# A change to a kernel

A Trainium2 kernel in raw Bass. Each change is traced through the code before it is run; then its result is given, and at the end why.

## The inputs

From the reference program:

~~~python
D_MODEL = 1024
BATCH = 1
SEQ = 1024
DEPTH = 2
DEC_BATCH = 1
DEC_SEQ = 64
PAST_LEN = 512
CHUNK = 64
WIDTH_A = 512
WIDTH_B = 512
MIX_WIDTH = WIDTH_A + WIDTH_B
SSM_GROUP_CH = 16
SSM_GROUPS = WIDTH_A // SSM_GROUP_CH
SSM_STATE = 64
POOL_WINDOWS = (2, 4, 8, 16)
POOL_GROUPS = len(POOL_WINDOWS)
POOL_GROUP_CH = WIDTH_B // POOL_GROUPS
POOL_HIST = max(POOL_WINDOWS) - 1
D_FF = 4 * D_MODEL
RMS_EPS = 1e-5
DT_MIN = 1e-3
DT_MAX = 1e-1
kernel_name = "s5_pool_hybrid_stream_step"
_drawn_inputs = setup_inputs
def setup_inputs(seed: int = 0) -> dict:
    key = jax.random.key(seed)
    ks = jax.random.split(key, 24)
    f32 = jnp.float32
    nrm = lambda k, s, sc: jax.random.normal(k, s, f32) * sc
    n_idx = jnp.arange(SSM_STATE, dtype=f32)
    lam_re = -0.5 + 0.01 * jax.random.normal(ks[5], (DEPTH, SSM_GROUPS, SSM_STATE), f32)
    lam_im = math.pi * n_idx[None, None, :] + 0.01 * jax.random.normal(ks[6], (DEPTH, SSM_GROUPS, SSM_STATE), f32)
    log_dt = jax.random.uniform(ks[7], (DEPTH, SSM_GROUPS), f32, math.log(DT_MIN), math.log(DT_MAX))
    return {
        "x_prompt": nrm(ks[0], (BATCH, SEQ, D_MODEL), 1.0),
        "x_sample": nrm(ks[1], (DEC_BATCH, DEC_SEQ, D_MODEL), 1.0),
        "state_ssm_re": nrm(ks[2], (DEPTH, DEC_BATCH, SSM_GROUPS, SSM_STATE), 0.1),
        "state_ssm_im": nrm(ks[3], (DEPTH, DEC_BATCH, SSM_GROUPS, SSM_STATE), 0.1),
        "state_pool": nrm(ks[4], (DEPTH, DEC_BATCH, POOL_HIST, WIDTH_B), 1.0),
        "g_mix": 1.0 + nrm(ks[8], (DEPTH, D_MODEL), 0.02),
        "g_ffn": 1.0 + nrm(ks[9], (DEPTH, D_MODEL), 0.02),
        "w_in": nrm(ks[10], (DEPTH, D_MODEL, MIX_WIDTH), D_MODEL ** -0.5),
        "ssm_lambda_re": lam_re,
        "ssm_lambda_im": lam_im,
        "ssm_log_dt": log_dt,
        "ssm_b_re": nrm(ks[11], (DEPTH, SSM_GROUPS, SSM_STATE, SSM_GROUP_CH), (2 * SSM_GROUP_CH) ** -0.5),
        "ssm_b_im": nrm(ks[12], (DEPTH, SSM_GROUPS, SSM_STATE, SSM_GROUP_CH), (2 * SSM_GROUP_CH) ** -0.5),
        "ssm_c_re": nrm(ks[13], (DEPTH, SSM_GROUPS, SSM_GROUP_CH, SSM_STATE), (2 * SSM_STATE) ** -0.5),
        "ssm_c_im": nrm(ks[14], (DEPTH, SSM_GROUPS, SSM_GROUP_CH, SSM_STATE), (2 * SSM_STATE) ** -0.5),
        "ssm_d": nrm(ks[15], (DEPTH, WIDTH_A), 1.0),
        "w_glu": nrm(ks[16], (DEPTH, WIDTH_A, WIDTH_A), WIDTH_A ** -0.5),
        "w_pool": nrm(ks[17], (DEPTH, POOL_GROUPS, POOL_GROUP_CH, POOL_GROUP_CH), POOL_GROUP_CH ** -0.5),
        "pool_scale": 1.0 + nrm(ks[18], (DEPTH, WIDTH_B), 0.05),
        "w_out": nrm(ks[19], (DEPTH, MIX_WIDTH, D_MODEL), MIX_WIDTH ** -0.5),
        "w_ff1": nrm(ks[20], (DEPTH, D_MODEL, D_FF), D_MODEL ** -0.5),
        "w_ff2": nrm(ks[21], (DEPTH, D_FF, D_MODEL), D_FF ** -0.5),
        "g_final": 1.0 + nrm(ks[22], (D_MODEL,), 0.02),
    }
def setup_inputs(seed=0):
    import zlib
    import numpy as np
    out = dict(_drawn_inputs(seed))
    spreads = {}
    factors = {'ssm_lambda_re': 3.14, 'ssm_c_re': 3.127, 'ssm_c_im': 3.169, 'g_final': 2.815}
    for name, (base, spread) in spreads.items():
        noise = np.random.default_rng([zlib.crc32(name.encode()), seed]).standard_normal(out[name].shape)
        drawn = base * np.exp(spread * noise) if base else spread * noise
        out[name] = __import__('jax').numpy.asarray(drawn.astype(out[name].dtype))
    for name, factor in factors.items():
        out[name] = (out[name] * factor).astype(out[name].dtype)
    return out
~~~

## The kernel

This version passes the check below. Parts that the changes do not touch are left out, as marked.

~~~python
from contextlib import ExitStack
import numpy as np
import concourse.bass as bass
from concourse import mybir
F32 = mybir.dt.float32
F32R = mybir.dt.float32r
ALU = mybir.AluOpType
ACT = mybir.ActivationFunctionType
P = 128
DM = 1024
LAYERS = 2
SEQ, DSEQ = 1024, 64
BLK = 8
JP, JS = SEQ // BLK, DSEQ // BLK
J = JP + JS
JW = J + 1
T = BLK * J
KD = DM // P
KA = 4
DFF = 4 * DM
GROUPS, CH, ST = 32, 16, 64
GP = GROUPS // 2
EPS = 1e-5
CHUNKS = ((0, 3), (3, 6), (6, 8))
WIDE = 3 * J
B_WIN, B_WOB, B_GLU, B_WOA, B_FF = 0, 8, 12, 14, 18
FFC = DFF // P // KD
NC = 2 * FFC
NB = B_FF + 2 * KD * FFC
T_WIN, T_POOL, T_WOB, T_GLU, T_WOA, T_FF = 0, 8, 12, 20, 24, 32
NT = T_FF + NC * (KA + KD)
NM = 17
C_LRE, C_LIM, C_LDT = 0, 16, 32
C_M = 48
C_BRE = C_M + NM * GP
C_BIM, C_CRE, C_CIM = C_BRE + 256, C_BRE + 512, C_BRE + 768
C_ID = C_BRE + 1024
C_HIST = C_ID + 128
C_RC = C_HIST + 64
NPP = C_RC + 64
L_FFN, L_NEXT, L_SCALE, NLP = 0, 8, 16, 20
D_D, D_INIT, ND = 0, 32, 64
TWO_PI = 6.283185307179586
C1 = 6.28125
# ... lines 45 to 50 stand in the diff
        order.extend(("sum", phase, c) for c in range(3))
    def turns(l, q):
        order.extend(("turn", l, q, ri) for ri in range(2))
    def kernels(l, q):
# ... lines 55 to 68 stand in the diff
        kernels(1, q)
    sums(2)
    for q in range(4):
        drives(1, q)
    sums(3)
    sums(4)
    return {name: n for n, name in enumerate(order)}
def hybrid_trunk(nc, x_in, w_blocks, w_pool, prep_in, gain0, layer_in, dstate_in,
                 y_out, pool_out, ssm_out):
    x_hist = nc.dram_tensor("x_kept", (KD, P, T), F32, kind="Internal").ap()
# ... lines 79 to 82 left out
    cy_dram = nc.dram_tensor("cy_dram", (LAYERS, P, GP, 2, P), F32, kind="Internal").ap()
    k_dram = nc.dram_tensor("k_dram", (LAYERS, CH, GROUPS, 240), F32, kind="Internal").ap()
    SM = small_numbers()
    with ExitStack() as ctx:
# ... lines 87 to 91 left out
        def sem(name):
            return ctx.enter_context(nc.semaphore(name))
# ... lines 94 to 103 left out
        H = KD * T
# ... lines 105 to 108 left out
        cy = at("carry_weights", 2 * H, [P, GP, 2, P])
        kin = at("intra_weights", 2 * H + 4096, [P, GROUPS, P])
# ... lines 111 to 167 left out
        A = R + 6144
        rms = at("rms", A, [P, T])
        late = at("dve_products_late", A, [P, 4, 4 * J])
        tr = at("work_r", A + 1088, [P, T])
        ts = at("work_s", A + 2176, [P, T])
        S = A + 3264
        ones = at("ones", S, [P, P])
# ... lines 175 to 177 left out
        eps_col = at("epsilon", S + 176, [P, 1])
        dd = at("d_and_init", S + 184, [P, ND])
        prep_of = [Prep(l) for l in range(LAYERS)]
        ps = [ctx.enter_context(nc.psum_tensor(f"tile{i}", [P, 3, 512], F32)) for i in range(2)]
# ... lines 182 to 185 left out
        tile_done = sem("tile_done")
        tile_free = sem("tile_free")
        small_done = sem("small_done")
        small_free = sem("small_free")
        carry_done = sem("carry_done")
        carry_free = sem("carry_free")
# ... lines 192 to 198 stand in the diff
        x_kept = sem("x_kept_s")
        rstd = sem("rstd")
        ones_set = sem("ones_set")
        dve = sem("dve_step")
        pp_in = sem("pp_in")
        dd_in = sem("dd_in")
        lp_in = sem("lp_in")
        ph_in = sem("ph_in")
        wp_in = sem("wp_in")
        angles_made = sem("angles_made")
        tables_made = sem("tables_made")
# ... lines 210 to 218 left out
        cy_out = sem("cy_out")
        k_out = sem("k_out")
        zero_set = sem("zero_set")
        k_zero = sem("k_zero")
# ... lines 223 to 225 left out
        hist_out_s = sem("hist_out_s")
        diff_made = sem("diff_made")
        ybh_made = sem("ybh_made")
        x_back = [sem(f"x_back{i}") for i in range(KD)]
        cy_in = sem("cy_in")
        kin_in = sem("kin_in")
        scan_v = sem("scan_v")
        st_v = sem("st_v")
        fin_out = sem("fin_out")
# ... lines 235 to 249 left out
        def halves(tile, flat, also=()):
# ... lines 251 to 271 left out
        def _(sp):
            def fetch(b):
                l, n = divmod(b, NB)
                if b > 1:
                    sp.wait_ge(wlo_made, b - 1)
                cc, n = divmod(n - B_FF, 8)
                if cc < 0 or n < KA:
                    src = w_blocks[b if cc < 0 else l * NB + B_FF + 16 * (cc // 2) + KA * (cc % 2) + n]
                    sp.dma_start(raw[:, b % 2, :], src).then_inc(raw_landed[b % 2], 16)
                else:
                    m = l * NB + B_FF + 16 * (cc // 2) + KD + 2 * (n - KA)
                    cols = slice(512 * (cc % 2), 512 * (cc % 2) + 512)
                    sp.dma_start(raw[:, b % 2, :].rearrange("p (a n) -> p a n", a=2),
                                 w_blocks[m:m + 2, :, cols].rearrange("a p n -> p a n")
                                 ).then_inc(raw_landed[b % 2], 16)
            def store_u(l, q):
                sp.wait_ge(tile_free, l * NT + q + 1 + 2)
                sp.dma_start(ua_dram[q * P:(q + 1) * P].rearrange("a t j -> a (t j)"),
                             (tr, ts)[q % 2][:, :]).then_inc(ua_out, 16)
            def turn_u(l, q):
                sp.wait_ge(ua_out, 16 * (KA * l + q + 1))
                for tau in range(BLK):
                    sp.dma_start(ublk[CH * tau:CH * tau + CH, 8 * q:8 * q + 8, :],
# ... lines 295 to 305 stand in the diff
                for b in range(2, B_FF + 2):
                    if 4 <= b < 8:
                        store_u(l, b - 4)
                    fetch(LB + b)
                    if b == 3:
                        sp.wait_ge(h_made, l * 16 + 8)
                        sp.dma_start(lp[:, :], layer_in[l]).then_inc(lp_in, 16)
                        sp.dma_start(ph[:, :], prep_in[l, :, C_HIST:NPP]).then_inc(ph_in, 16)
                        if l:
                            sp.wait_ge(x_kept, 16 * KD)
# ... lines 316 to 339 stand in the diff
                            sp.dma_start(ya[:, q, :], ya_dram[q * P:(q + 1) * P].rearrange("a t j -> a (t j)")
                                         ).then_inc(ya_in[q], 16)
                for b in range(B_FF + 2, NB + 2):
                    if LB + b < LAYERS * NB:
                        fetch(LB + b)
                    if l == 0 and b == B_FF + 2:
                        sp.wait_ge(zlo_made, KA)
                        sp.wait_ge(st_v, 4)
                        load_prep(1)
                    if l == 0 and b == B_FF + 8 * 6:
                        sp.wait_ge(rot_out, 16)
                        sp.wait_ge(bt_out, 64)
                        sp.wait_ge(cy_out, 256)
                        sp.wait_ge(k_out, 256)
                        sp.dma_start(rot[:, :, :, :, :].rearrange("p h i g j -> p (h i g j)"), rot_dram).then_inc(rot_in, 16)
                        sp.dma_start(bt_all[:, :, :, :], bt_dram).then_inc(bt_in, 16)
        @block.tensor
        def _(pe):
            def products(tile, slot, col, k, xh, xl, first, last):
                for n, (wt, xt) in enumerate(((whi, xh), (whi, xl), (wlo, xh))):
                    lhs = wt[:, slot, col * P:(col + 1) * P]
                    for c, (a, b) in enumerate(CHUNKS):
                        mm = pe.matmul(ps[tile][:, c, 0:(b - a) * J], lhs, xt[:, k, a * J:b * J],
                                       start=(first and n == 0), stop=(last and n == 2))
                return mm
            def product(tile, slot, col0, n_k, xh, xl, ready=None, backwards=False):
                order = list(range(n_k))[::-1] if backwards else list(range(n_k))
                for k in order:
                    if ready:
                        ready(k)
                    mm = products(tile, slot, col0 + k, k, xh, xl, k == order[0], k == order[-1])
                mm.then_inc(tile_done, 1)
            def tile_at(n):
                pe.wait_ge(tile_free, n + 1)
            def block_at(b):
                pe.wait_ge(wlo_made, b + 1)
            def small_at(n):
                pe.wait_ge(small_free, n + 1)
                return sm[n % 2]
# ... lines 379 to 387 stand in the diff
                for ri in range(2):
                    out = small_at(SM["turn", l, q, ri])
                    for g in range(4):
                        mm = pe.transpose(out[:, g * P:(g + 1) * P],
                                          d.xq[:, ri, g, :, :].rearrange("p t c -> p (t c)"),
                                          d.pp[:, C_ID:C_ID + P])
                    mm.then_inc(small_done, 1)
            def kernels(l, q):
                d = prep_of[l]
                pe.wait_ge(y_quart, l * 4 + q + 1)
                for gl in range(2):
                    out = small_at(SM["kernel", l, q, gl])
                    rows = slice(ST * gl, ST * gl + ST)
                    for g in range(4):
                        for ri, b in enumerate((d.bbr, d.bbi)):
                            mm = pe.matmul(out[0:CH, g * P:(g + 1) * P], b[rows, 4 * q + g, :],
                                           d.yq[rows, ri, g, 0:BLK, :].rearrange("p t c -> p (t c)"),
                                           start=(ri == 0), stop=(ri == 1))
                    mm.then_inc(small_done, 1)
            def drives(l, q):
                pe.wait_ge(ublk_in[q], 16 * BLK * (l + 1))
                if l == 0:
                    pe.wait_ge(small_free, SM["turn", 0, q, 1] + 1 + 2)
                elif q == 0:
                    pe.wait_ge(bt_in, 16)
                for g in range(4):
# ... lines 414 to 416 left out
                    for gl in range(2):
                        for ri in range(2):
                            mm = pe.matmul(out[ST * gl:ST * gl + ST, ri * J:(ri + 1) * J],
                                           bt[:, ri, ST * gl:ST * gl + ST],
                                           ublk[:, 2 * (4 * q + g) + gl, :], start=True, stop=True)
                    mm.then_inc(small_done, 1)
            pe.wait_ge(ones_set, 1)
            for l in range(LAYERS):
                LB, LT = l * NB, l * NT
                for t in range(KD):
                    tile_at(LT + t)
                    block_at(LB + t)
# ... lines 429 to 447 stand in the diff
                for i in range(KA):
                    k = KA - 1 - i
                    tile_at(LT + T_POOL + i)
                    pe.wait_ge(diff_made, l * KA + i + 1)
                    for c, (a, b) in enumerate(CHUNKS):
                        out = ps[i % 2][:, c, 0:(b - a) * J].rearrange("p (t j) -> p t j", j=J)
                        pe.matmul(out[:, :, 0:JP], wp[:, k, :], ub[:, k, a:b, 2:2 + JP], start=True, stop=True)
                        mm = pe.matmul(out[:, :, JP:J], wp[:, k, :], ub[:, k, a:b, JP + 4:J + 4],
                                       start=True, stop=True)
                    mm.then_inc(tile_done, 1)
# ... lines 458 to 462 left out
                def wob(n):
                    half_tile(B_WOB, T_WOB, n, ybh, ybl, None if n else
                              lambda k: pe.wait_ge(tile_free, LT + T_POOL + KA - k + 2), True)
                def carry(q):
                    if q == 0:
                        pe.wait_ge(small_free, SM["drive", l, GP - 1] + 1 + 2)
                        if l == 0:
                            pe.wait_ge(small_free, SM["kernel", 0, 3, 1] + 1 + 2)
                        pe.wait_ge(kin_in, 16 * BLK * (l + 1))
                        pe.wait_ge(cy_in, 16 * (l + 1))
                    pe.wait_ge(st_v, l * 4 + q + 1)
                    for u in range(4 * q, 4 * q + 4):
# ... lines 475 to 478 left out
                        for i in range(2):
# ... lines 480 to 483 left out
                            mm = pe.matmul(out, cy[rows, g, 1, :], w[rows, g, 1, 0:J], start=False, stop=True)
                        mm.then_inc(carry_done, 1)
# ... lines 486 to 513 left out
                for cc in range(NC):
# ... lines 515 to 538 left out
                    for m in range(2):
                        products((n + m) % 2, 0, KA * m + KA - 1, KA - 1, ghi, glo, False, True).then_inc(tile_done, 1)
                    for m in range(2, KD):
# ... lines 542 to 545 left out
                        if l == 0 and m == 3 and cc in PREP_CHUNKS:
                            kernels(1, PREP_CHUNKS[cc])
            for c in range(3):
                sum_part(4, c)
        @block.scalar
        def _(act):
            act.sem_inc(small_free, 2)
# ... lines 553 to 555 left out
            def ahead(b, last_tile):
                if b < LAYERS * NB:
                    act.wait_ge(tile_done, last_tile + 1)
# ... lines 559 to 565 stand in the diff
                    act.activation(hhi[:, m, :], x[:, m, :], ACT.Copy, scale=gain[:, m:m + 1]).then_inc(hhi_made, 1)
# ... lines 567 to 572 stand in the diff
                    act.activation(rms[:, a * J:b * J], sm[n % 2][:, 0:(b - a) * J], ACT.Sqrt,
                                   scale=1.0 / DM, bias=eps_col[:, :]).then_inc(small_free, 1)
            def turns(l, q):
                d = prep_of[l]
                if l == 0 and q:
                    act.wait_ge(small_done, SM["drive", 0, 4 * q - 1] + 1)
# ... lines 579 to 583 left out
                for ri in range(2):
                    n = SM["turn", l, q, ri]
                    act.wait_ge(small_done, n + 1)
                    act.activation(d.bt[:, :, ri, :], sm[n % 2][:, :].rearrange("p (g n) -> p g n", n=P),
                                   ACT.Copy).then_inc(small_free, 1)
            def kernels(l, q):
                d = prep_of[l]
                if l * 4 + q:
                    act.wait_ge(k_out, 32 * (l * 4 + q))
                if l == 0 and q == 0:
                    act.wait_ge(ua_out, 16 * KA)
                for gl in range(2):
                    n = SM["kernel", l, q, gl]
                    act.wait_ge(small_done, n + 1)
                    act.activation(d.kst[:, gl, :, :], sm[n % 2][0:CH, :].rearrange("p (g n) -> p g n", n=P),
                                   ACT.Copy).then_inc(small_free, 1)
            def drives(l, q):
                for g in range(4 * q, 4 * q + 4):
                    n = SM["drive", l, g]
                    act.wait_ge(small_done, n + 1)
                    act.activation(w[:, g, :, 0:J], sm[n % 2][:, 0:2 * J].rearrange("p (r j) -> p r j", j=J),
# ... lines 605 to 611 stand in the diff
                act.wait_ge(angles_made, l + 1)
                act.activation(d.mag[:, :, :], d.mag[:, :, :], ACT.Exp).then_inc(prep_a, 1)
                act.activation(d.s[:, :, :], d.r[:, :, :], ACT.Sin).then_inc(prep_a, 1)
# ... lines 615 to 633 stand in the diff
                LB, LT = l * NB, l * NT
                for t in range(KD):
                    ahead(LB + t + 2, LT + t)
                    if t == 0:
                        roots(2 * l)
                    if l == 0:
                        if 3 <= t < 7:
# ... lines 641 to 648 stand in the diff
                act.dma_start(pool_out[l], hist[:, :, :, :, :].rearrange("p k t n j -> p (k t n j)")
                              ).then_inc(hist_out_s, 16)
                act.wait_ge(lp_in, 16 * (l + 1))
                for i in range(KA):
                    k = KA - 1 - i
                    act.wait_ge(tile_done, LT + T_POOL + i + 1)
                    for pt_, out in halves(ps[i % 2], ybh[:, k, :]):
                        ins = act.activation(out, pt_, ACT.Copy, scale=lp[:, L_SCALE + k:L_SCALE + k + 1])
                    ins.then_inc(ybh_made, 1)
                def wob_ahead(i):
                    ahead(LB + B_WOB + i + 2, LT + T_WOB + 2 * i + 1)
                def carried(q):
# ... lines 661 to 666 left out
                    for tau in range(BLK):
                        act.dma_start(ya_dram[q * P:(q + 1) * P, tau, :].rearrange("(g c) j -> c g j", c=CH),
                                      ublk[CH * tau:CH * tau + CH, 8 * q:8 * q + 8, :]).then_inc(ya_out[q], 16)
# ... lines 670 to 695 left out
                for m in range(KA):
                    act.wait_ge(tile_done, LT + T_GLU + m + 1)
# ... lines 698 to 702 left out
                    act.wait_ge(tile_free, LT + T_GLU + m + 1 + 2)
                    act.activation(yah[:, m, :], ya[:, m, :], ACT.Copy).then_inc(yah_made, 1)
                for m in range(KD):
                    act.wait_ge(tile_free, LT + T_WOA + m + 1 + 2)
# ... lines 707 to 710 left out
                for cc in range(NC):
                    for m in range(KA):
                        n = ff1_tile(l, cc, m)
                        act.wait_ge(tile_free, n + 1 + 2)
                        act.activation(ghi[:, m, :], tr[:, :], ACT.Square).then_inc(ghi_made, 1)
# ... lines 716 to 723 left out
                    for m in range(KD):
                        n = ff2_tile(l, cc, m)
                        if cc == NC - 1:
                            act.wait_ge(tile_free, n + 1 + 2)
# ... lines 728 to 740 left out
            act.wait_ge(hist_out_s, 16 * LAYERS)
            act.wait_ge(fin_out, 16 * LAYERS)
        @block.vector
        def _(v):
            step = Steps(v, dve)
            v.sem_inc(tile_free, 2)
# ... lines 747 to 756 left out
            def low_h(m, n, gain):
                v.wait_ge(hhi_made, n + 1)
                v.scalar_tensor_tensor(hlo[:, m, :], x[:, m, :], gain[:, m:m + 1], f32(hhi[:, m, :]),
# ... lines 760 to 766 stand in the diff
                return ap.unsqueeze(1).broadcast_to([P, n, GP])
            def angles(l):
                d = prep_of[l]
                lre, lim = d.pp[:, C_LRE:C_LRE + GP], d.pp[:, C_LIM:C_LIM + GP]
                ms = d.pp[:, C_M:C_M + NM * GP].rearrange("p (m g) -> p m g", g=GP)
                v.wait_ge(prep_a, l * 4 + 1)
                tt(d.q[:, 1, :], lre, d.q[:, 0, :], ALU.mult)
                tt(d.q[:, 2, :], lim, d.q[:, 0, :], ALU.mult)
                step.wait()
                tt(d.mag[:, :, :], ms, over(d.q[:, 1, :], NM), ALU.mult)
                tt(d.th[:, :, :], ms, over(d.q[:, 2, :], NM), ALU.mult)
                step.wait()
                step(v.tensor_scalar(d.k[:, :, :], d.th[:, :, :], 1.0 / TWO_PI, MAGIC, ALU.mult, ALU.add))
                step.wait()
                step(v.tensor_scalar(d.k[:, :, :], d.k[:, :, :], MAGIC, None, ALU.subtract))
                step.wait()
                step(v.scalar_tensor_tensor(d.r[:, :, :], d.k[:, :, :], -C1, d.th[:, :, :], ALU.mult, ALU.add))
                step.wait()
                step(v.scalar_tensor_tensor(d.r[:, :, :], d.k[:, :, :], -C2, d.r[:, :, :], ALU.mult, ALU.add))
                step.wait()
                step(v.scalar_tensor_tensor(d.r[:, :, :], d.k[:, :, :], -C3, d.r[:, :, :], ALU.mult, ALU.add))
                step.wait()
                v.tensor_scalar(d.r[:, :, :], d.r[:, :, :], 3.1415925, -3.1415925, ALU.min,
                                ALU.max).then_inc(angles_made, 1)
            def discretised(l):
# ... lines 792 to 797 stand in the diff
                step.wait()
                tt(d.pwr[:, :, :], d.mag[:, :, :], d.th[:, :, :], ALU.mult)
                tt(d.pwi[:, :, :], d.mag[:, :, :], d.s[:, :, :], ALU.mult)
                step(v.tensor_copy(rmag[:, :], d.mag[:, NM - 1, :]))
                step(v.tensor_copy(d.phase[:, 0, :], d.th[:, NM - 1, :]))
                step(v.tensor_copy(d.phase[:, 1, :], d.s[:, NM - 1, :]))
# ... lines 804 to 850 left out
            def rotations(l, piece):
# ... lines 852 to 874 left out
            def drive_weights(l, q):
                d = prep_of[l]
                if q:
                    v.wait_ge(small_done, SM["turn", l, q - 1, 1] + 1)
                if l and q == 0:
                    v.wait_ge(rot_out, 16)
                pr, pi = (t[:, 0:BLK, 4 * q:4 * q + 4].rearrange("p m g -> p g m").unsqueeze(3)
                          .broadcast_to([P, 4, BLK, CH]) for t in (d.pwr, d.pwi))
                br, bi = (t[:, 4 * q:4 * q + 4, :].unsqueeze(2).broadcast_to([P, 4, BLK, CH]) for t in (d.bbr, d.bbi))
                t0, t1 = (d.pt[:, i, 0:512].rearrange("p (g m c) -> p g m c", m=BLK, c=CH) for i in range(2))
                step.wait()
                tt(t0, pr, br, ALU.mult)
                tt(t1, pi, bi, ALU.mult)
                step.wait()
                tt(d.xq[:, 0, :, :, :], t0, t1, ALU.subtract)
                step.wait()
                tt(t0, pr, bi, ALU.mult)
                tt(t1, pi, br, ALU.mult)
                step.wait()
                v.tensor_tensor(d.xq[:, 1, :, :, :], t0, t1, ALU.add).then_inc(x_quart, 1)
                v.wait_ge(x_quart, l * 4 + q + 1)
            def carry_weights(l, q):
                d = prep_of[l]
                if q:
                    v.wait_ge(small_done, SM["kernel", l, q - 1, 1] + 1)
                    v.wait_ge(cy_out, 32 * (l * 4 + q))
                cr = d.pp[:, C_CRE:C_CRE + 256].rearrange("p (g c) -> p g c", c=CH)
                ci = d.pp[:, C_CIM:C_CIM + 256].rearrange("p (g c) -> p g c", c=CH)
                pr, pi = (t[:, BLK:2 * BLK + 1, 4 * q:4 * q + 4].rearrange("p m g -> p g m").unsqueeze(3)
                          .broadcast_to([P, 4, BLK + 1, CH]) for t in (d.pwr, d.pwi))
                t0, t1 = (d.pt[:, i, :].rearrange("p (g m c) -> p g m c", m=BLK + 1, c=CH) for i in range(2))
                ab = [[t[:, 4 * q:4 * q + 4, :].unsqueeze(2).broadcast_to([P, 4, BLK + 1, CH]) for t in pair]
                      for pair in ((cr, ci), (d.nci, cr))]
                step.wait()
                tt(t0, pr, ab[0][0], ALU.mult)
                tt(t1, pi, ab[0][1], ALU.mult)
                step.wait()
                tt(d.yq[:, 0, :, :, :], t0, t1, ALU.subtract)
                step.wait()
                tt(t0, pr, ab[1][0], ALU.mult)
                tt(t1, pi, ab[1][1], ALU.mult)
                step.wait()
                v.tensor_tensor(d.yq[:, 1, :, :, :], t0, t1, ALU.subtract).then_inc(y_quart, 1)
                v.wait_ge(y_quart, l * 4 + q + 1)
            def fix_kernel(l, q):
                d = prep_of[l]
                diag = d.diag[:, :].rearrange("p (g c) -> p g c", c=CH)
                eye = d.pp[0:CH, C_ID:C_ID + CH].unsqueeze(1).broadcast_to([CH, 8, CH])
                of = dd[0:CH, D_D + 8 * q:D_D + 8 * q + 8].unsqueeze(2).broadcast_to([CH, 8, CH])
                if q == 0:
                    v.wait_ge(dd_in, 16 * (l + 1))
                step.wait()
                tt(diag, eye, of, ALU.mult)
                step.wait()
                v.wait_ge(small_free, SM["kernel", l, q, 1] + 1 + 2)
                lag0 = d.kst[:, :, :, 0:CH].rearrange("p a g c -> p g a c")
                v.tensor_tensor(lag0, lag0, diag.rearrange("p (g a) c -> p g a c", a=2),
                                ALU.add).then_inc(k_fixed, 1)
# ... lines 933 to 969 left out
            def pre(l, q, tmp=scratch):
                v.wait_ge(small_free, SM["drive", l, 4 * q + 3] + 1 + 2)
                if l and q == 0:
                    v.wait_ge(rot_in, 16)
                if l == 0 and q % 2 == 0:
                    v.wait_ge(rot_made, q // 2 + 1)
                turned(q, -1, 0, tmp)
            def scan(l, q):
                if q == 0:
                    v.wait_ge(dd_in, 16 * (l + 1))
                step.wait()
                for g in range(4 * q, 4 * q + 4):
                    for ri in range(2):
                        step(v.tensor_tensor_scan(w[:, g, ri, 0:JP], rmag[:, g:g + 1].to_broadcast([P, JP]),
                                                  w[:, g, ri, 0:JP], 0.0, ALU.mult, ALU.add))
                        step(v.tensor_tensor_scan(w[:, g, ri, JP:J], rmag[:, g:g + 1].to_broadcast([P, JS]),
                                                  w[:, g, ri, JP:J], dd[:, D_INIT + ri * GP + g:D_INIT + ri * GP + g + 1],
                                                  ALU.mult, ALU.add))
            def post(l, q, tmp=late):
# ... lines 989 to 991 left out
                for s, j in enumerate((JP, J)):
# ... lines 993 to 997 left out
                v.wait_ge(st_v, l * 4 + q + 1)
                step.wait()
# ... lines 1000 to 1020 stand in the diff
                    v.wait_ge(tile_done, LT + t + 1)
                    if t >= 2:
                        v.wait_ge(ua_out, 16 * (KA * l + t - 1))
                    for pt_, out, r in halves(ps[t % 2], (tr, ts)[t % 2][:, :], (rms[:, :],)):
                        ins = v.tensor_tensor(out, pt_, r, ALU.mult)
                    ins.then_inc(tile_free, 1)
                    split_lo(LB + t + 2)
                def win_b(t):
                    k = KD - 1 - t
                    v.wait_ge(tile_done, LT + t + 1)
                    if l == 0 and t == KD - 1:
                        v.wait_ge(small_done, SM["turn", 0, 3, 1] + 1)
                    step(v.memset(ub[:, k, :, 0:2], 0.0))
                    if t == KA:
                        v.wait_ge(ph_in, 16 * (l + 1))
                    step(v.tensor_copy(ub[:, k, :, JP + 2:JP + 4],
                                       ph[:, 16 * k:16 * k + 16].rearrange("p (t j) -> p t j", j=2)))
                    for ch, (a, b) in (((0, 2), (0, 6)), ((2, 3), (6, 8))):
                        nt = (b - a) // (ch[1] - ch[0])
                        src = ps[t % 2][:, ch[0]:ch[1], 0:nt * J].rearrange("p c (t j) -> p c t j", j=J)
                        r = rms[:, a * J:b * J].rearrange("p (c t j) -> p c t j", t=nt, j=J)
                        dst = ub[:, k, a:b, :].rearrange("p (c t) j -> p c t j", t=nt)
                        for f, g in ((slice(0, JP), slice(2, JP + 2)), (slice(JP, J), slice(JP + 4, J + 4))):
                            ins = v.tensor_tensor(dst[:, :, :, g], src[:, :, :, f], r[:, :, :, f], ALU.mult)
                    ins.then_inc(tile_free, 1)
                    v.wait_ge(tile_free, LT + t + 1 + 2)
                    for n, e in ((0, JP), (1, J + 2)):
                        ins = v.tensor_copy(hist[:, k, :, n, :], ub[:, k, :, e:e + 2])
                    ins.then_inc(hist_made, 1)
                    split_lo(LB + t + 2)
                def y_b(i):
# ... lines 1052 to 1056 left out
                    ins.then_inc(tile_free, 1)
                def add_to_x(n, m):
                    v.wait_ge(tile_done, n + 1)
                    for pt_, xt in halves(ps[n % 2], x[:, m, :]):
                        ins = v.tensor_tensor(xt, pt_, xt, ALU.add)
                    ins.then_inc(tile_free, 1)
                def wob(m):
                    v.wait_ge(x_back[m], 16 * (l + 1))
                    add_to_x(LT + T_WOB + m, m)
                    if m % 2 and m < 7:
                        split_lo(LB + B_WOB + m // 2 + 2)
# ... lines 1068 to 1074 stand in the diff
                    drive_weights(0, 0)
                    win_a(2)
# ... lines 1077 to 1106 stand in the diff
                    pre(0, 2, late)
                    scan(0, 2)
                    wob(1)
                    post(0, 2)
                    wob(2)
                    pre(0, 3, late)
                    scan(0, 3)
# ... lines 1114 to 1154 left out
                for m in range(KA):
                    v.wait_ge(sig_made, l * KA + m + 1)
                    v.tensor_tensor(ya[:, m, :], ya[:, m, :], (tr, ts)[m % 2][:, :], ALU.mult).then_inc(tile_free, 1)
# ... lines 1158 to 1167 left out
                for cc in range(NC):
                    for m in range(KA):
                        n = ff1_tile(l, cc, m)
                        v.wait_ge(tile_done, n + 1)
                        for pt_, out, r in halves(ps[n % 2], tr[:, :], (rms[:, :],)):
                            ins = v.scalar_tensor_tensor(out, pt_, 0.0, r, ALU.max, ALU.mult)
                        ins.then_inc(tile_free, 1)
                        v.wait_ge(tile_free, n + 1 + 2)
                        v.tensor_tensor(ts[:, :], tr[:, :], tr[:, :], ALU.mult).then_inc(sq_v, 1)
# ... lines 1177 to 1180 left out
                        v.tensor_tensor(glo[:, m, :], ts[:, :], f32(ghi[:, m, :]), ALU.subtract).then_inc(hid_made, 1)
# ... lines 1182 to 1193 left out
                    for m in range(KD):
# ... lines 1195 to 1198 left out
                        if l == 0 and m == 6 and cc in PREP_CHUNKS:
                            fix_kernel(1, PREP_CHUNKS[cc])
# ... lines 1201 to 1203 left out
            for m in range(KD):
                v.scalar_tensor_tensor(x[:, m, :], x[:, m, :], lp[:, L_NEXT + m:L_NEXT + m + 1], rms[:, :],
                                       ALU.mult, ALU.mult).then_inc(y_made, 1)
        @block.gpsimd
# ... lines 1208 to 1221 stand in the diff
                pool.dma_start(rot_dram, prep_of[1].rot[:, :, :, :, :].rearrange("p h i g j -> p (h i g j)")
                               ).then_inc(rot_out, 16)
            def drive_weights_out(q):
                pool.wait_ge(small_free, SM["turn", 1, q, 1] + 1 + 2)
                pool.dma_start(bt_dram[:, 4 * q:4 * q + 4, :, :], prep_of[1].bt[:, :, :, :]).then_inc(bt_out, 16)
            def carry_weights_out(l, q):
                pool.wait_ge(y_quart, l * 4 + q + 1)
                for ri in range(2):
                    pool.dma_start(cy_dram[l, :, 4 * q:4 * q + 4, ri, :],
                                   prep_of[l].yq[:, ri, :, 1:BLK + 1, :].rearrange("p g m c -> p g (m c)")
                                   ).then_inc(cy_out, 16)
            def kernels_out(l, q):
                pool.wait_ge(k_fixed, l * 4 + q + 1)
# ... lines 1235 to 1240 stand in the diff
            pool.wait_ge(zero_set, 1)
# ... lines 1242 to 1254 stand in the diff
                drive_weights_out(q)
# ... lines 1256 to 1262 stand in the diff
    d = xp.shape[-1]
    a = np.concatenate([xp.reshape(JP, BLK, d), xs.reshape(JS, BLK, d)], axis=0)
    return np.ascontiguousarray(a.transpose(2, 1, 0)).reshape(d // P, P, T)
# ... lines 1266 to 1269 left out
def kernel(**inputs):
# ... lines 1271 to 1274 left out
    x_in = _frames(a["x_prompt"][0], a["x_sample"][0])
# ... lines 1276 to 1332 left out
~~~

## The check

Each version is built for the chip and then run in the instruction-level simulator with its race detector on. The run must end, and the outputs must be finite and agree with the reference within bounds. A version can fail by a data race, a semaphore race, a deadlock, NaN or inf, wrong values, a read of memory that it has not written, or a refusal by the build. The simulator fills memory that was never written with NaN and refuses most reads of bytes that still belong to an earlier tile.

## Change 1, to the kernel above

~~~diff
--- before.py
+++ after.py
@@ -45,6 +45,7 @@
 C2 = 0.00193500518798828125
 C3 = TWO_PI - C1 - C2
 MAGIC = 12582912.0
+KERNEL_AFTER = {3: 0, 4: 1, 6: 2, 7: 3}
 def small_numbers():
     order = []
     def sums(phase):
@@ -55,14 +56,13 @@
         order.extend(("kernel", l, q, gl) for gl in range(2))
     def drives(l, q):
         order.extend(("drive", l, 4 * q + g) for g in range(4))
-    sums(0)
     for t in range(2, 8):
         if 3 <= t < 7:
             drives(0, t - 3)
         if t < 6:
             turns(0, t - 2)
-        if t >= 4:
-            kernels(0, t - 4)
+        if t in KERNEL_AFTER:
+            kernels(0, KERNEL_AFTER[t])
     sums(1)
     for q in range(4):
         turns(1, q)
@@ -192,7 +192,8 @@
         const_in = sem("const_in")
         x_in_s = [sem(f"x_in{i}") for i in range(KD)]
         sq_made = sem("sq_made")
-        first_sq = sem("first_sq")
+        sq_summed = sem("sq_summed")
+        roots_made = sem("roots_made")
         sq_added = sem("sq_added")
         hhi_made = sem("hhi_made")
         h_made = sem("h_made")
@@ -295,11 +296,12 @@
                                  ua_dram[q * P:(q + 1) * P, tau, :].rearrange("(g c) j -> c g j", c=CH)
                                  ).then_inc(ublk_in[q], 16)
             def load_prep(l):
-                sp.dma_start(prep_of[l].pp[:, :], prep_in[l, :, 0:C_HIST]).then_inc(pp_in, 16)
+                sp.dma_start(prep_of[l].pp[:, 0:C_BRE], prep_in[l, :, 0:C_BRE]).then_inc(pp_in, 16)
+                sp.dma_start(prep_of[l].pp[:, C_BRE:], prep_in[l, :, C_BRE:C_HIST]).then_inc(pp_in, 16)
                 sp.dma_start(dd[:, :], dstate_in[l]).then_inc(dd_in, 16)
             sp.dma_start(g0[:, :], gain0).then_inc(const_in, 16)
+            load_prep(0)
             fetch(0)
-            load_prep(0)
             fetch(1)
             for l in range(LAYERS):
                 LB, LT = l * NB, l * NT
@@ -316,24 +318,6 @@
                         sp.dma_start(wp[:, :, :].rearrange("p k d -> p (k d)"), w_pool[l]).then_inc(wp_in, 16)
                     if 4 <= b < 8:
                         turn_u(l, b - 4)
-                    if b == B_WOB + 2:
-                        sp.wait_ge(tile_done, LT + KD)
-                        sp.wait_ge(cy_out, 128 * (l + 1))
-                        sp.dma_start(cy[:, :, :, :], cy_dram[l]).then_inc(cy_in, 16)
-                        sp.wait_ge(k_out, 128 * (l + 1))
-                        sp.wait_ge(k_zero, 32)
-                        for tau in range(BLK):
-                            a = CH * (BLK - 1 - tau)
-                            sp.dma_start(kin[CH * tau:CH * tau + CH, :, :],
-                                         k_dram[l, :, :, a:a + P]).then_inc(kin_in, 16)
-                        sp.wait_ge(tile_free, LT + T_POOL + KA + 2)
-                        for m in range(6):
-                            sp.dma_start(x[:, m, :], (x_in, x_hist)[l][m]).then_inc(x_back[m], 16)
-                    if b == B_WOB + 3:
-                        sp.wait_ge(hist_out_s, 16 * (l + 1))
-                        sp.wait_ge(fin_out, 16 * (l + 1))
-                        for m in range(6, KD):
-                            sp.dma_start(x[:, m, :], (x_in, x_hist)[l][m]).then_inc(x_back[m], 16)
                     if b == B_GLU + 1:
                         for q in range(4):
                             sp.wait_ge(ya_out[q], 16 * BLK * (l + 1))
@@ -379,9 +363,15 @@
             def sum_part(phase, c):
                 a, b = CHUNKS[c]
                 out = small_at(SM["sum", phase, c])
-                pe.wait_ge(sq_added, 7 * phase + 7)
+                pe.wait_ge(sq_added, 7 * phase)
                 pe.matmul(out[:, 0:(b - a) * J], ones[:, :], rms[:, a * J:b * J],
                           start=True, stop=True).then_inc(small_done, 1)
+            def summed(m):
+                pe.wait_ge(sq_made, m + 1)
+                for c, (a, b) in enumerate(CHUNKS):
+                    mm = pe.matmul(ps[1][:, c, 0:(b - a) * J], ones[:, :], (rms, tr, ts)[m % 3][:, a * J:b * J],
+                                   start=(m == 0), stop=(m == KD - 1))
+                mm.then_inc(sq_summed, 1)
             def turns(l, q):
                 d = prep_of[l]
                 pe.wait_ge(x_quart, l * 4 + q + 1)
@@ -429,19 +419,24 @@
                     def ready(k):
                         if t == 0:
                             pe.wait_ge(h_made, l * 16 + k + 1)
-                        if t == 1 and k == 1:
-                            sum_part(2 * l, 0)
-                            sum_part(2 * l, 1)
-                        if t == 1 and k == 4:
-                            sum_part(2 * l, 2)
+                        if l and t == 1 and k == 1:
+                            sum_part(2, 0)
+                            sum_part(2, 1)
+                        if l and t == 1 and k == 4:
+                            sum_part(2, 2)
+                        if l == 0 and t == 0 and k:
+                            summed(k - 1)
+                    if l == 0 and t == 1:
+                        summed(KD - 1)
+                        pe.wait_ge(roots_made, 3)
                     product(t % 2, t % 2, 0, KD, hhi, hlo, ready)
                     if l == 0:
                         if 3 <= t < 7:
                             drives(0, t - 3)
                         if 2 <= t < 6:
                             turns(0, t - 2)
-                        if t >= 4:
-                            kernels(0, t - 4)
+                        if t in KERNEL_AFTER:
+                            kernels(0, KERNEL_AFTER[t])
                     elif 2 <= t < 6:
                         drives(1, t - 2)
                 pe.wait_ge(wp_in, 16 * (l + 1))
@@ -559,7 +554,7 @@
                     split_hi(b)
             def finish(m, phase, gain, keep):
                 if m > 2:
-                    act.wait_ge(sq_added, 7 * phase + m - 2)
+                    act.wait_ge(sq_added, 7 * (phase - 1) + m - 2)
                 dst = (tr, ts)[m % 2] if m else rms
                 act.activation(dst[:, :], x[:, m, :], ACT.Square).then_inc(sq_made, 1)
                 if gain is not None:
@@ -567,6 +562,12 @@
                 if keep is not None:
                     act.dma_start(keep, x[:, m, :]).then_inc(x_kept, 16)
             def roots(phase):
+                if phase == 0:
+                    act.wait_ge(sq_summed, KD)
+                    for c, (a, b) in enumerate(CHUNKS):
+                        act.activation(rms[:, a * J:b * J], ps[1][:, c, 0:(b - a) * J], ACT.Sqrt,
+                                       scale=1.0 / DM, bias=eps_col[:, :]).then_inc(roots_made, 1)
+                    return
                 for c, (a, b) in enumerate(CHUNKS):
                     n = SM["sum", phase, c]
                     act.wait_ge(small_done, n + 1)
@@ -605,7 +606,7 @@
                                    ACT.Copy).then_inc(small_free, 1)
             def exponents(l):
                 d = prep_of[l]
-                act.wait_ge(pp_in, 16 * (l + 1))
+                act.wait_ge(pp_in, 32 * l + (32 if l else 16))
                 act.activation(d.q[:, 0, :], d.pp[:, C_LDT:C_LDT + GP], ACT.Exp).then_inc(prep_a, 1)
             def sines(l):
                 d = prep_of[l]
@@ -615,19 +616,17 @@
                 act.activation(d.k[:, :, :], d.r[:, :, :], ACT.Sin, scale=0.5).then_inc(prep_a, 1)
             for m in range(KD):
                 act.dma_start(x[:, m, :], x_in[m]).then_inc(x_in_s[m], 16)
+            exponents(0)
             split_hi(0)
             act.wait_ge(const_in, 16)
             for m in range(KD):
                 act.wait_ge(x_in_s[m], 16)
-                if m % 2 == 0:
-                    if m > 2:
-                        act.wait_ge(sq_added, m - 2)
-                    act.activation((tr if m else rms)[:, :], x[:, m, :], ACT.Square).then_inc(sq_made, 1)
                 act.activation(hhi[:, m, :], x[:, m, :], ACT.Copy, scale=g0[:, m:m + 1]).then_inc(hhi_made, 1)
-                if m == 1:
-                    exponents(0)
-                if m == 3:
+                if m == 0:
                     sines(0)
+                if m > 2:
+                    act.wait_ge(sq_summed, m - 2)
+                act.activation((rms, tr, ts)[m % 3][:, :], x[:, m, :], ACT.Square).then_inc(sq_made, 1)
             split_hi(1)
             act.wait_ge(ones_set, 1)
             for l in range(LAYERS):
@@ -641,8 +640,8 @@
                             drives(0, t - 3)
                         if 2 <= t < 6:
                             turns(0, t - 2)
-                        if t >= 4:
-                            kernels(0, t - 4)
+                        if t in KERNEL_AFTER:
+                            kernels(0, KERNEL_AFTER[t])
                     elif 2 <= t < 6:
                         drives(1, t - 2)
                 act.wait_ge(hist_made, l * KA + KA)
@@ -760,7 +759,10 @@
                                        ALU.mult, ALU.subtract).then_inc(h_made, 1)
             def inverse(phase):
                 for c, (a, b) in enumerate(CHUNKS):
-                    v.wait_ge(small_free, SM["sum", phase, c] + 1 + 2)
+                    if phase:
+                        v.wait_ge(small_free, SM["sum", phase, c] + 1 + 2)
+                    else:
+                        v.wait_ge(roots_made, c + 1)
                     v.reciprocal(rms[:, a * J:b * J], rms[:, a * J:b * J]).then_inc(rstd, 1)
                 v.wait_ge(rstd, 3 * phase + 3)
             def over(ap, n):
@@ -792,6 +794,7 @@
                 d = prep_of[l]
                 lre, lim = d.pp[:, C_LRE:C_LRE + GP], d.pp[:, C_LIM:C_LIM + GP]
                 v.wait_ge(prep_a, l * 4 + 4)
+                v.wait_ge(pp_in, 32 * (l + 1))
                 tt(d.th[:, :, :], d.k[:, :, :], d.k[:, :, :], ALU.mult)
                 step.wait()
                 step(v.tensor_scalar(d.th[:, :, :], d.th[:, :, :], -2.0, 1.0, ALU.mult, ALU.add))
@@ -1000,21 +1003,17 @@
             v.memset(eps_col[:, :], EPS)
             v.memset(ones[:, :], 1.0).then_inc(ones_set, 1)
             v.memset(zero[:, :], 0.0).then_inc(zero_set, 1)
+            angles(0)
             split_lo(0)
             v.wait_ge(const_in, 16)
             for m in range(KD):
                 v.wait_ge(x_in_s[m], 16)
-                if m % 2:
-                    if m > 2:
-                        v.wait_ge(sq_added, m - 2)
-                    v.tensor_tensor(ts[:, :], x[:, m, :], x[:, m, :], ALU.mult).then_inc(first_sq, 1)
                 low_h(m, m, g0)
-                if m == 1:
-                    angles(0)
-                if m == 4:
+                if m == 3:
                     discretised(0)
             split_lo(1)
             rotations(0, 0)
+            rotations(0, 1)
             for l in range(LAYERS):
                 LB, LT = l * NB, l * NT
                 def win_a(t):
@@ -1068,7 +1067,6 @@
                 if l == 0:
                     inverse(0)
                     win_a(0)
-                    rotations(0, 1)
                     rotations(0, 2)
                     win_a(1)
                     rotations(0, 3)
@@ -1077,30 +1075,30 @@
                     drive_weights(0, 1)
                     carry_weights(0, 0)
                     win_a(3)
+                    drive_weights(0, 2)
+                    carry_weights(0, 1)
+                    fix_kernel(0, 0)
+                    win_b(4)
                     pre(0, 0)
-                    drive_weights(0, 2)
                     scan(0, 0)
-                    win_b(4)
                     drive_weights(0, 3)
-                    carry_weights(0, 1)
+                    win_b(5)
+                    carry_weights(0, 2)
+                    fix_kernel(0, 1)
                     pooled(0, 3)
-                    win_b(5)
-                    fix_kernel(0, 0)
-                    carry_weights(0, 2)
+                    win_b(6)
+                    carry_weights(0, 3)
                     pooled(0, 2)
-                    pre(0, 1)
-                    win_b(6)
-                    fix_kernel(0, 1)
-                    carry_weights(0, 3)
+                    fix_kernel(0, 2)
+                    win_b(7)
                     pooled(0, 1)
-                    scan(0, 1)
-                    win_b(7)
-                    fix_kernel(0, 2)
                     pooled(0, 0)
                     v.wait_ge(lp_in, 16)
                     for i in range(KA):
                         y_b(i)
                     fix_kernel(0, 3)
+                    pre(0, 1, late)
+                    scan(0, 1)
                     post(0, 0)
                     post(0, 1)
                     wob(0)
@@ -1208,14 +1206,9 @@
         def _(pool):
             def add_squares(phase):
                 for m in range(1, KD):
-                    if phase == 0:
-                        pool.wait_ge(sq_made, m // 2 + 1)
-                        if m % 2:
-                            pool.wait_ge(first_sq, (m + 1) // 2)
-                    else:
-                        pool.wait_ge(sq_made, 8 * phase - 4 + m + 1)
+                    pool.wait_ge(sq_made, 8 * phase + m + 1)
                     if m > 1:
-                        pool.wait_ge(sq_added, 7 * phase + m - 1)
+                        pool.wait_ge(sq_added, 7 * (phase - 1) + m - 1)
                     pool.tensor_tensor(rms[:, :], rms[:, :], (tr, ts)[m % 2][:, :], ALU.add).then_inc(sq_added, 1)
             def rotations_out():
                 pool.wait_ge(rot_made, 4)
@@ -1235,6 +1228,26 @@
                 for gl in range(2):
                     pool.dma_start(k_dram[l, :, 8 * q + gl:8 * q + 8:2, 112:240],
                                    prep_of[l].kst[:, gl, :, :]).then_inc(k_out, 16)
+            def x_back_in(l, first, last):
+                for m in range(first, last):
+                    pool.dma_start(x[:, m, :], (x_in, x_hist)[l][m]).then_inc(x_back[m], 16)
+            def carry_in(l):
+                pool.wait_ge(tile_done, l * NT + KD)
+                pool.wait_ge(cy_out, 128 * (l + 1))
+                pool.dma_start(cy[:, :, :, :], cy_dram[l]).then_inc(cy_in, 16)
+                pool.wait_ge(k_out, 128 * (l + 1))
+                pool.wait_ge(k_zero, 32)
+                for tau in range(BLK):
+                    a = CH * (BLK - 1 - tau)
+                    pool.dma_start(kin[CH * tau:CH * tau + CH, :, :],
+                                   k_dram[l, :, :, a:a + P]).then_inc(kin_in, 16)
+            def x_first_back(l):
+                pool.wait_ge(tile_free, l * NT + T_POOL + KA + 2)
+                x_back_in(l, 0, 6)
+            def x_last_back(l):
+                pool.wait_ge(hist_out_s, 16 * (l + 1))
+                pool.wait_ge(fin_out, 16 * (l + 1))
+                x_back_in(l, 6, KD)
             def states_out(l):
                 pool.wait_ge(st_v, l * 4 + 4)
                 pool.dma_start(ssm_out[l], fin[:, :, :, :].rearrange("p s r g -> p (s r g)")).then_inc(fin_out, 16)
@@ -1242,13 +1255,13 @@
             for l in range(LAYERS):
                 pool.dma_start(k_dram[l, :, :, 0:112], zero[:, :].unsqueeze(1).broadcast_to([CH, GROUPS, 112])
                                ).then_inc(k_zero, 16)
-            add_squares(0)
             for q in range(4):
                 carry_weights_out(0, q)
-                if q:
-                    kernels_out(0, q - 1)
-            kernels_out(0, 3)
+                kernels_out(0, q)
+            carry_in(0)
+            x_first_back(0)
             states_out(0)
+            x_last_back(0)
             add_squares(1)
             rotations_out()
             for q in range(4):
@@ -1256,7 +1269,10 @@
                 carry_weights_out(1, q)
                 kernels_out(1, q)
             add_squares(2)
+            carry_in(1)
+            x_first_back(1)
             states_out(1)
+            x_last_back(1)
             add_squares(3)
             add_squares(4)
 def _frames(xp, xs):
~~~

### Trace

1. Hunks in order.
 - `KERNEL_AFTER` and `small_numbers`: phase 0 sums leave the small-slot numbering; layer 0 kernels run after t = 3, 4, 6, 7.
 - Semaphores: `first_sq` goes, `sq_summed` and `roots_made` come.
 - `load_prep`: one `pp` DMA becomes two, both on `pp_in`; `load_prep(0)` moves ahead of `fetch(0)`.
 - SP loses the `cy`, `kin` and `x_back` loads; gpsimd gains them.
 - PE: `sum_part` threshold, `summed` into `ps[1]`, guards for layer 0.
 - ACT: `finish`, `roots`, `exponents`, all eight squares, `kernels`.
 - Vector: `inverse`, a `pp_in` wait in `discretised`, early `angles(0)`, reordered layer 0.
 - gpsimd: `add_squares` counts, no phase 0, new load helpers.

2. Small slots. Does the numbering match the issue order? PE at t = 3 issues `drives(0, 0)`, `turns(0, 1)`, `kernels(0, 0)`, and `small_numbers` appends the same order. At t = 2 only `turns(0, 0)` runs, with numbers 0 and 1, opened by `act.sem_inc(small_free, 2)`. At t = 5 neither side has a kernel; at t = 7 both have `kernels(0, 3)`. ACT follows the same table. The counts agree.

3. Squares. Buffers are `(rms, tr, ts)[m % 3]`. Squares 0, 1 and 2 need no reuse wait. Square 3 writes `rms` after `sq_summed` reaches 1, thus after `summed(0)`. Square 7 writes `tr` after 5, thus after `summed(4)`, the last reader of `tr`. PE issues `summed(k - 1)` at k = 1..7 of t = 0 and `summed(7)` before t = 1. Can this lock? `summed(0)` sits behind `h_made` 2, which needs `hhi_made` 2; ACT makes that before the first wait at m = 3. At m = 7, `summed(4)` sits behind `h_made` 6, already supplied. It moves forward.

4. PSUM for those sums. `ps[1]` has three 2 KiB banks of at most 408 fp32 columns, and tile 0 uses `ps[0]`. Each chunk starts at m = 0 and stops at m = 7. Could tile 1 overwrite the sums before ACT reads them? `pe.wait_ge(roots_made, 3)` precedes its product. ACT waits `sq_summed` 8 before reading `ps[1]` and overwriting `rms`, whose last square is m = 6. ACT first waits `tile_done` 1, which product 0 gives before the roots. `inverse(0)` waits `roots_made` per chunk. Closed.

5. Later phase counts. `add_squares(1)` waits `sq_made` from 10 to 16 and leaves `sq_added` at 7; `sum_part(1)` waits 7. For phase 2 the waits start at `sq_made` 18 and `sq_added` ends at 14, matching `sum_part(2)`. `finish` at m = 3, phase 1 waits `sq_added` 1, the addition that last read `ts`. These counts agree.

6. Layer 0 kernel order. ACT's `kernels(0, 0)` waits `ua_out` 64, now at t = 3. Store 3 needs `tile_free` 6, supplied by `win_a(3)`. Up to that increment the call waits only `tile_done` 4 and `ua_out` 32, and PE makes the tile before its own `kernels(0, 0)`. SP reaches b = 7 after `fetch(6)`, which needs `wlo_made` 5, supplied by the split after `win_a(2)`. No cycle. `carry_weights(0, 1)` waits kernel 0 and `cy_out` 32; gpsimd issues that output before waiting for `k_fixed` 1. `carry_weights(0, 2)` waits `cy_out` 64, behind `kernels_out(0, 0)`, already enabled by `fix_kernel(0, 0)`. `carry_weights(0, 3)` waits 96, enabled by `fix_kernel(0, 1)`. `fix_kernel(0, 3)` follows tile 7. No cycle in the printed lines.

7. Loads moved to gpsimd. The explicit waits go along. Which implicit SP waits are lost? SP had waited `x_kept` 16 * KD at b = 3 before later reading `x_hist`. On gpsimd `x_first_back(1)` waits `tile_free` of the last pool tile. Those tiles follow PE's `wp_in` 32, whose DMA SP issues after its `x_kept` wait, so the DRAM writes are ordered by a chain. For layer 0, `wob(0)` needs only `x_back[0]`, issued before `states_out(0)` waits `st_v` 4; `wob(1)` and `wob(2)` are also among the first six. Closed against deadlock.

8. Vector scratch. `pre(0, 1, late)` overlays `rms` and `tr`. It runs after `win_b(7)`, the last printed reader of that `rms`, and after the pool tiles. The bodies of `turned`, `rotations` and `post`, and the addresses in `Prep`, are left out, so aliases with `kst` or rotation scratch cannot be decided here.

9. Prep input. The writers are now
 `sp.dma_start(prep_of[l].pp[:, 0:C_BRE], ...).then_inc(pp_in, 16)`
 `sp.dma_start(prep_of[l].pp[:, C_BRE:], ...).then_inc(pp_in, 16)`.
 Nothing stands between them on SP. ACT's `exponents(0)` waits `32 * 0 + 16` = 16 and reads `d.pp[:, C_LDT:C_LDT + GP]`, columns 32 to 47, in the first piece. Does 16 identify the first DMA?

10. The first piece covers 48 + 17 * 16 = 320 columns, the second 1152. Both target up to 128 partitions and post increments as engines finish. The Trainium skill's DMA page says a DMA's 16 increments come from engines that finish independently, and that two in-flight DMAs sharing a semaphore can fill a count before the earlier one has landed. It also says the same queue gives no completion order. So 16 can consist of, say, 10 increments of the first piece and 6 of the second, while ACT reads `pp` columns still being written. `angles(0)` reads `lre`, `lim` and `ms` through the same weak chain from `prep_a` 1.

11. Is there another guard? `exponents(0)` now precedes `split_hi(0)` and the `const_in` wait; before it stand only `act.sem_inc(small_free, 2)` and the x DMA issue, with no wait. `discretised` waits 32, but on Vector and later. Layer 1 waits 64 in `exponents(1)`, the full total, so only layer 0 is open. Other printed partial counts differ: `turn_u` waits for each `ua_out` before SP issues the next `store_u`, and `cy_out` 32 is waited before the next `y_quart`. At these two waits no later DMA is in flight on the same count, unlike this one.

12. Ranking. The arithmetic, PSUM handover and kernel order close. The ambiguous wait on `pp_in` at 16 exists on every schedule, at the very start, because both DMAs are issued back to back. A detector that follows increments should name it as a wait which different increments can meet. The stale read of `pp` is the consequence of that wait. The forecast is a semaphore race on `pp_in`.

Verdict before the run: it fails with a semaphore race (chance of passing: 8 in 100).

### Result

The version failed with a semaphore race.

~~~text
SemaphoreRace: Activation (I-13727) waits for semaphore $129 pp_in >= 16, which can be met by SP (I-134) (incremented it to 16) and also by SP (I-135) (incremented it to 32): on hardware the wait may pass after either.
~~~

## Trying a fix

Steps 9 and 10 found this fault. I-134 and I-135, which the message credits with counts 16 and 32, are the two `load_prep(0)` pieces; I-13727 is the wait in `exponents(0)`. A repair can give the `C_BRE:` piece its own count, which `discretised` awaits, so the early start stays.

~~~diff
--- before.py
+++ after.py
@@ -203,4 +203,5 @@
         dve = sem("dve_step")
         pp_in = sem("pp_in")
+        pp_rest_in = sem("pp_rest_in")
         dd_in = sem("dd_in")
         lp_in = sem("lp_in")
@@ -298,5 +299,5 @@
             def load_prep(l):
                 sp.dma_start(prep_of[l].pp[:, 0:C_BRE], prep_in[l, :, 0:C_BRE]).then_inc(pp_in, 16)
-                sp.dma_start(prep_of[l].pp[:, C_BRE:], prep_in[l, :, C_BRE:C_HIST]).then_inc(pp_in, 16)
+                sp.dma_start(prep_of[l].pp[:, C_BRE:], prep_in[l, :, C_BRE:C_HIST]).then_inc(pp_rest_in, 16)
                 sp.dma_start(dd[:, :], dstate_in[l]).then_inc(dd_in, 16)
             sp.dma_start(g0[:, :], gain0).then_inc(const_in, 16)
@@ -607,5 +608,5 @@
             def exponents(l):
                 d = prep_of[l]
-                act.wait_ge(pp_in, 32 * l + (32 if l else 16))
+                act.wait_ge(pp_in, 16 * (l + 1))
                 act.activation(d.q[:, 0, :], d.pp[:, C_LDT:C_LDT + GP], ACT.Exp).then_inc(prep_a, 1)
             def sines(l):
@@ -795,5 +796,5 @@
                 lre, lim = d.pp[:, C_LRE:C_LRE + GP], d.pp[:, C_LIM:C_LIM + GP]
                 v.wait_ge(prep_a, l * 4 + 4)
-                v.wait_ge(pp_in, 32 * (l + 1))
+                v.wait_ge(pp_rest_in, 16 * (l + 1))
                 tt(d.th[:, :, :], d.k[:, :, :], d.k[:, :, :], ALU.mult)
                 step.wait()
~~~

Each semaphore now gets 16 per layer from one DMA. Layer 1 is loaded only after `st_v` 4, behind both layer 0 waits, so 16 and 32 each name one load. `exponents` and `angles` read columns below `C_BRE`; the printed readers of the rest follow `discretised`. One more semaphore is used. The remaining risk is a second fault in the reordered vector work, whose scratch addresses are left out. Chance of passing: 72 in 100.

The patched version passed the check.

The run confirms that each count on `pp_in` and `pp_rest_in` now has one source, and that the reordered kernel raises no second fault in the simulator; it was not run on a chip. The patch cures the fault. It gives up nothing of the change, and spends one more semaphore. `exponents(1)` now waits 32, the first pieces only, where it had waited for all 64. No other printed place needs the same mending.

## Why change 1 failed

The deciding rule comes from the message and from the Trainium skill's DMA page: a count below the total that DMAs in flight can post on one semaphore does not say which of them has landed. Before the change, `pp` came in one DMA, whose 16 per layer was the whole count. By that page a chip could be harmed by stale inputs (not run).

The trace in hindsight. The forecast was right, and steps 9 and 10 decided it. The piece sizes recount to 320 and 1152 columns, and the failing version's layer 1 wait to 64, the full total. Step 8 left the aliases in `Prep` and the bodies of `turned`, `rotations` and `post` open because those lines are left out; step 11's claim that only the `sem_inc` and the x DMA issue precede `exponents(0)` also passes over a few left-out ACT lines. The patched version passed with only the second piece's semaphore and the two waits on these loads changed, so the small-slot order, the squares in `ps[1]` and the loads moved to gpsimd raise no complaint in the simulator.

To carry over. When several DMAs can be in flight on one semaphore, as when one load is split so that a consumer can start early, check that no wait is for only a part of the total that they can post on it.
